# A change to a kernel

A Trainium2 kernel in raw Bass. Each change is traced through the code before it is run; then its result is given, and at the end why.

## The inputs

From the reference program:

~~~python
D_MODEL = 1024
BATCH = 1
SEQ = 512
DEPTH = 2
GRID_W = 64
CTX_LEN = 256
N_Q_HEADS = 8
N_KV_HEADS = 2
GROUP = N_Q_HEADS // N_KV_HEADS
HEAD_DIM = 64
ATTN_WIDTH = N_Q_HEADS * HEAD_DIM
KV_WIDTH = N_KV_HEADS * HEAD_DIM
CONV_WIDTH = D_MODEL - ATTN_WIDTH
IN_WIDTH = ATTN_WIDTH + 2 * KV_WIDTH + 2 * CONV_WIDTH
CONV_KERNEL = 31
CONV_PAD = CONV_KERNEL // 2
WINDOW = 128
BLOCK_Q = 128
SPAN = BLOCK_Q + 2 * WINDOW
D_FF = -(-8 * D_MODEL // (3 * 256)) * 256
ROPE_BASE = 10000.0
ROPE_HALF = HEAD_DIM // 2
ROPE_FREQS = HEAD_DIM // 4
EPS = 1e-6
NEG_INF = -1e30
SCALE = HEAD_DIM ** -0.5
kernel_name = "hybrid_swa_conformer_dit"
_drawn_inputs = setup_inputs
def setup_inputs(seed: int = 0) -> dict:
    key = jax.random.key(seed)
    ks = jax.random.split(key, 20)
    f32 = jnp.float32
    nrm = lambda k, shape, s: jax.random.normal(k, shape, f32) * s
    return {
        "x": nrm(ks[0], (BATCH, SEQ, D_MODEL), 1.0),
        "c": nrm(ks[1], (BATCH, D_MODEL), 1.0),
        "ctx": nrm(ks[2], (BATCH, CTX_LEN, D_MODEL), 1.0),
        "c_ctx": nrm(ks[3], (D_MODEL,), 1.0),
        "w_ada": nrm(ks[4], (DEPTH, D_MODEL, 6 * D_MODEL), D_MODEL ** -0.5),
        "b_ada": nrm(ks[5], (DEPTH, 6 * D_MODEL), 0.02),
        "g_mix": 1.0 + nrm(ks[6], (DEPTH, D_MODEL), 0.05),
        "w_in": nrm(ks[7], (DEPTH, D_MODEL, IN_WIDTH), D_MODEL ** -0.5),
        "attn_sink": nrm(ks[8], (DEPTH, N_Q_HEADS), 1.0),
        "w_dw": nrm(ks[9], (DEPTH, CONV_KERNEL, CONV_WIDTH), CONV_KERNEL ** -0.5),
        "b_dw": nrm(ks[10], (DEPTH, CONV_WIDTH), 0.02),
        "ln_g": 1.0 + nrm(ks[11], (DEPTH, CONV_WIDTH), 0.05),
        "ln_b": nrm(ks[12], (DEPTH, CONV_WIDTH), 0.02),
        "g_attn_out": 1.0 + nrm(ks[13], (DEPTH, ATTN_WIDTH), 0.05),
        "g_conv_out": 1.0 + nrm(ks[14], (DEPTH, CONV_WIDTH), 0.05),
        "w_out": nrm(ks[15], (DEPTH, D_MODEL, D_MODEL), D_MODEL ** -0.5),
        "g_ffn": 1.0 + nrm(ks[16], (DEPTH, D_MODEL), 0.05),
        "w_gate_up": nrm(ks[17], (DEPTH, D_MODEL, 2 * D_FF), D_MODEL ** -0.5),
        "w_down": nrm(ks[18], (DEPTH, D_FF, D_MODEL), D_FF ** -0.5),
        "g_final": 1.0 + nrm(ks[19], (D_MODEL,), 0.05),
    }
def setup_inputs(seed=0):
    import zlib
    import numpy as np
    out = dict(_drawn_inputs(seed))
    spreads = {}
    factors = {'attn_sink': 8.0, 'b_dw': 3.931, 'ln_b': 5.275}
    for name, (base, spread) in spreads.items():
        noise = np.random.default_rng([zlib.crc32(name.encode()), seed]).standard_normal(out[name].shape)
        drawn = base * np.exp(spread * noise) if base else spread * noise
        out[name] = __import__('jax').numpy.asarray(drawn.astype(out[name].dtype))
    for name, factor in factors.items():
        out[name] = (out[name] * factor).astype(out[name].dtype)
    return out
~~~

## The kernel

This version passes the check below. Parts that the changes do not touch are left out, as marked.

~~~python
import math
from contextlib import ExitStack
import numpy as np
import concourse.bass as bass
from concourse import mybir
F32, F32R, BF16 = mybir.dt.float32, mybir.dt.float32r, mybir.dt.bfloat16
ALU, ACT, AX = mybir.AluOpType, mybir.ActivationFunctionType, mybir.AxisListType
P = 128
D = 1024
DT = D // P
DEPTH = 2
N, L = 512, 256
T = N + L
TB, NB, LB = T // P, N // P, L // P
HEADS, KV, HD = 8, 2, 64
GRP = HEADS // KV
AW = HEADS * HD
CW = D - AW
CT = CW // P
TAPS = 31
PAD = TAPS // 2
# ... lines 22 to 33 left out
CC = N + PAD
# ... lines 35 to 81 left out
def hybrid_backbone(nc, xT, params, w_ada, w_conv, w_mix, w_out, w_gu, w_dn0, w_dn1, w_dn2,
                    rope, ident_in, masks_in, out):
    with ExitStack() as ctx:
        def sb(name, shape, dt=F32):
            return ctx.enter_context(nc.sbuf_tensor(name, shape, dt))
        def sem(name):
            return ctx.enter_context(nc.semaphore(name))
        x = sb("x", [P, DT, T])
        raw = [sb(f"raw{j}", [P, DT, P]) for j in range(2)]
        wH = [sb(f"w_high{j}", [P, DT, P], F32R) for j in range(2)]
        wL = [sb(f"w_low{j}", [P, DT, P], F32R) for j in range(2)]
# ... lines 93 to 100 left out
        ssum = sb("ssum", [P, T])
        sq = [sb(f"sq{j}", [P, T]) for j in range(2)]
        tmp = [sb(f"tmp{j}", [P, T]) for j in range(2)]
        act_out = sb("act_out", [P, T])
        rs = sb("inv_root", [P, T])
# ... lines 106 to 117 left out
        ident = sb("ident", [P, P])
        identb = sb("identb", [P, P], BF16)
        maskb = sb("maskb", [P, 2, P], BF16)
        mean_col = sb("mean_col", [P, 2])
        ones = sb("ones", [P, P])
        pick = sb("pick_stream", [P, 2, 32])
        per_tok = sb("per_tok", [P, 2, TB])
        mx = sb("row_max", [P, 4])
        marks = sb("marks", [P, 2])
        nmax = sb("neg_max", [P, 4])
        nsink = sb("nsink", [P, DEPTH, HEADS])
# ... lines 129 to 135 stand in the diff
            with ExitStack() as s:
                z = s.enter_context(nc.sbuf_tensor("z_padded", [P, CT, ZW], F32))
                cv = s.enter_context(nc.sbuf_tensor("conv", [P, CT, T], F32))
                K2 = s.enter_context(nc.sbuf_tensor("k_stacked", [P, KV, 2, T], F32R))
                Q2 = s.enter_context(nc.sbuf_tensor("q_stacked", [P, HEADS, T], F32R))
            with ExitStack() as s:
                conv_high = s.enter_context(nc.sbuf_tensor("conv_high", [P, CT, ZW], F32R))
                conv_low = s.enter_context(nc.sbuf_tensor("conv_low", [P, CT, T], F32R))
                s.enter_context(nc.sbuf_tensor("gap_k_stacked", [P, KV * 2 * T], F32))
                attn_high = s.enter_context(nc.sbuf_tensor("attn_high", [P, CT, T], F32R))
                attn_low = s.enter_context(nc.sbuf_tensor("attn_low", [P, CT, T], F32R))
            with ExitStack() as s:
                s.enter_context(nc.sbuf_tensor("gap_z_conv", [P, CT * (ZW + T)], F32))
                s.enter_context(nc.sbuf_tensor("gap_k", [P, KV * 2 * T + HEADS * T - 2 * SH * RW], F32))
# ... lines 150 to 152 left out
            with ExitStack() as s:
                s.enter_context(nc.sbuf_tensor("gap_conv", [P, CT * (ZW + T)], F32))
                ada_in_u = s.enter_context(nc.sbuf_tensor("ada_in_u", [P, AGW], F32))
            with ExitStack() as s:
                s.enter_context(nc.sbuf_tensor("gap_ff", [P, 2 * max(CHUNKS) * T + 16], F32))
                ada_in_ff = s.enter_context(nc.sbuf_tensor("ada_in_ff", [P, AGW], F32))
            with ExitStack() as s:
                s.enter_context(nc.sbuf_tensor("gap_line", [P, 8], F32))
# ... lines 161 to 168 left out
        with ExitStack() as s:
            prob = s.enter_context(nc.sbuf_tensor("prob", [P, 3, 5 * P], F32))
            V = s.enter_context(nc.sbuf_tensor("v_tokens", [P, TB, KV * HD], F32))
            s.enter_context(nc.sbuf_tensor("gap", [P, CT * HW - 5 * P * 3 - TB * KV * HD], F32))
            aT = s.enter_context(nc.sbuf_tensor("attn_out", [P, CT, T], F32))
            s.enter_context(nc.sbuf_tensor("gap2", [P, CT * (HW - T)], F32))
            PT = s.enter_context(nc.sbuf_tensor("probT", [P, 2, 5, GRP, P], F32))
        bank = ctx.enter_context(nc.psum_tensor("banks", [P, 8, 512], F32))
        wide = bank[:].rearrange("p b n -> p (b n)")
        ADA, SMALL, BC, PTB = 4, 5, 6, 4
        probs = [prob[:, 0, :], prob[:, 1, :], prob[:, 2, :], act_out[:, 0:5 * P]]
        def score_place(u, keys):
            at = 1024 * (u % 2) + (P if len(keys) == 5 else 0)
# ... lines 182 to 190 left out
        w_high, w_low = sem("w_high_ready"), sem("w_low_ready")
        gemm = sem("gemm_tile_done")
        slot_free = [sem(f"slot_read_out{j}") for j in range(2)]
        consts, cond_ok, casts_ok, nsink_ok = sem("constants_set"), sem("cond_ready"), sem("casts_ready"), sem("neg_sink_ready")
# ... lines 195 to 197 left out
        sum_ok, tok_mm, tok_root = sem("feature_sum_ready"), sem("token_mean_done"), sem("token_root_done")
        diag_ok, bc_ok = sem("diagonal_ready"), sem("stat_broadcast_done")
        sq_ok, sq_used = sem("square_ready"), sem("square_added")
        high_ok, h_ok, rs_ok = sem("h_high_ready"), sem("h_tile_ready"), sem("inv_root_ready")
# ... lines 202 to 213 left out
        ln_d, ln_y, ln_s = sem("conv_centred"), sem("conv_scaled"), sem("conv_silu_done")
        conv_sum, conv_hi, conv_lo = sem("conv_sum_ready"), sem("conv_high_ready"), sem("conv_low_ready")
# ... lines 216 to 220 left out
        def col(name, i, layer=0):
# ... lines 222 to 231 left out
        def product(slot, context):
            if context:
                return wide[:, 1024 * slot:1024 * slot + T], lambda ap: ap[:, 0:T]
            return bank[:, 2 * slot:2 * slot + 2, 0:N // 2], lambda ap: ap[:, 0:N].rearrange("p (h n) -> p h n", h=2)
        def gains(layer, which, context, k):
            return [(a, b, gain[:, layer, which, k, v:v + 1]) for a, b, v in streams(context)]
        def normal_from(layer, c):
            return DT if layer == 0 else PLAIN if c == 0 else 0
# ... lines 240 to 250 stand in the diff
                h_index[s] = n
                n += CT if s[1] == "an" else DT
        sq_index, n = {}, 0
        for l in range(DEPTH):
            for s, tiles in [("x", DT)] * (l == 0) + [("cn", CT), ("an", CT), ("oa", DT), ("dn2", DT)]:
                sq_index[l, s] = n
                n += tiles
        groups = [(l, q) for l in range(DEPTH) for q in range(len(queries(l)))]
        group_index = {g: i for i, g in enumerate(groups)}
        ADA_IN = {(0, "u"): 1, (0, "qkv"): 2, (0, "gu0"): 3, (0, "gu1"): 4, (0, "dn1"): 5}
        ON_PE = ("u", "qkv")
# ... lines 262 to 266 left out
        def ada_units(layer, name, block):
# ... lines 268 to 270 left out
            at = (0, 1, 1, 2, 2, 3, 3, 4) if name == "qkv" else [blocks // DT * k for k in range(DT)]
# ... lines 272 to 288 left out
        def _(sp):
# ... lines 290 to 297 left out
            def load_first(j):
                sp.dma_start(raw[j][:].rearrange("p k m -> p (k m)"), w_mix[0, j, 0]).then_inc(raw_in[j], 16)
# ... lines 300 to 310 left out
            for layer in range(DEPTH):
                for name, pairs, ktiles in PHASES:
# ... lines 313 to 319 left out
                    if (layer, name) in ADA_IN:
                        late = []
                        for i in range(pairs):
                            for j in range(2):
                                if base + i > 0:
                                    sp.wait_ge(w_low, 2 * (base + i) + j - 1)
# ... lines 326 to 331 left out
                    else:
                        with sp.Fori(0, pairs) as i:
                            for j in range(2):
                                sp.wait_ge(w_low, i * 2 + (2 * base + j - 1))
# ... lines 336 to 341 left out
        def _(pe):
            mm = nc.tensor.matmul
# ... lines 344 to 351 left out
            def ada_sum(g):
                pe.wait_ge(ada_read, DT * (g - 2))
                for v in range(2):
                    for q in range(4):
                        last = mm(bank[32 * q:32 * q + 32, ADA, :], pick[:, v, :], ada_sums[v][:, 512 * q:512 * q + 512],
                                  start=(v == 0), stop=(v == 1), tile_position=(0, 32 * q))
                last.then_inc(ada_mm, 1)
            def ada_turn(g):
                pe.wait_ge(ada_rowed, g + 1)
                for j in range(4):
# ... lines 362 to 368 stand in the diff
            def stat_tokens(key, blocks):
                sum_ready(key)
                width = mean_col[:, 0:1] if key[1] in ("n1", "n2") else mean_col[:, 1:2]
                for b in range(blocks):
                    last = mm(bank[:, SMALL, b:b + 1], ssum[:, P * b:P * b + P], width, start=True, stop=True)
                last.then_inc(tok_mm, 1)
            def stat_broadcast(key, blocks):
                if key[1] == "mean":
                    sum_ready(key)
                    pe.wait_ge(conv_ok, (CT - 1) * (key[0] + 1))
                    lat, con = ssum[:, 0:N], ssum[:, N:T]
                else:
                    pe.wait_ge(diag_ok, root_index[key] + 1)
                    if key[1] == "cn":
                        pe.wait_ge(a_ok, group_index[key[0], len(queries(key[0])) - 1] + 1)
                    if key[1] == "an":
                        pe.wait_ge(rs_ok, rs_index[key[0], "cn"] + 1)
# ... lines 386 to 390 left out
                last.then_inc(bc_ok, 1)
# ... lines 392 to 405 left out
            def gemm_block(layer, name, i, j, ktiles, rhsH, rhsL, cols, ready=None, after=()):
                pe.wait_ge(w_low, i * 2 + (2 * FIRST[layer, name] + j + 1))
# ... lines 408 to 410 left out
            def conv_tile(layer, k):
# ... lines 412 to 415 left out
                if k == 1:
                    pe.wait_ge(rs_ok, rs_index[layer, "n1"] + 1)
# ... lines 418 to 426 left out
            def last_gu(c):
                layer, name = 1, f"gu{c}"
                key = (layer, "n2")
                plain = normal_from(layer, c)
# ... lines 431 to 471 left out
            def out_phase(layer, name, blocks):
                high, low = (conv_high, conv_low) if name == "ob" else (attn_high, attn_low)
                for t in range(DT):
                    i, j, m = t // 4, t // 2 % 2, t % 2
                    if m == 0:
                        pe.wait_ge(w_low, 2 * (FIRST[layer, name] + i) + j + 1)
# ... lines 478 to 493 left out
            def attention(layer, blocks):
# ... lines 495 to 497 left out
                def scores(n):
# ... lines 499 to 512 left out
                    parts, at = [], first
# ... lines 514 to 526 left out
                def turn(n):
# ... lines 528 to 533 left out
                    for m in range(len(keys)):
                        last = nc.tensor.transpose(wide[:, 512 * PTB + P * m:512 * PTB + P * m + P],
                                                   probs[u % 4][:, P * m:P * m + P], ident[:])
                    last.then_inc(pt_ps, 1)
                def values(q, m):
                    g, b, keys = qs[q]
                    n = group_index[layer, q]
# ... lines 541 to 547 stand in the diff
                        last = mm(bank[HD * odd:HD * odd + HD, BC + n % 2, 0:2 * P], V[:, keys[m], HD * g:HD * g + HD],
                                  PT[:, n % 2, m, 2 * odd:2 * odd + 2, :].rearrange("p h q -> p (h q)"),
                                  start=(m == 0), stop=(m == len(keys) - 1), tile_position=(0, HD * odd))
# ... lines 551 to 553 left out
                gemm_block(layer, "qkv", 2, 1, DT, hH, hL, mod_cols(blocks == TB),
                           after=[(4, lambda: scores(0))])
                if turn_last:
                    ada_turn(ADA_IN[layer, "qkv"])
# ... lines 558 to 566 left out
                for n in range(len(order)):
# ... lines 568 to 570 left out
                    if n >= GRP:
                        q = n // GRP - 1
                        for m in range(len(qs[q][2])):
                            if m * GRP // len(qs[q][2]) == n % GRP:
# ... lines 575 to 585 stand in the diff
                    stat_tokens((0, "n1"), TB)
                elif k == 4:
                    stat_broadcast((0, "n1"), TB)
                else:
                    keep_busy(3)
            pe.wait_ge(const_in, 16)
            ada_turn(0)
            keep_busy(9)
            for layer in range(DEPTH):
# ... lines 595 to 617 left out
                            conv_tile(layer, CONV_AFTER["qkv", 2 * i + j])
                attention(layer, blocks)
                stat_tokens((layer, "cn"), blocks)
# ... lines 621 to 623 left out
                for c, tiles in enumerate(CHUNKS):
                    if layer:
                        last_gu(c)
                    else:
                        phase(layer, f"gu{c}", DT, hH, hL, mod_cols(context), (h_ok, h_index[layer, "n2"]) if c == 0 else None,
# ... lines 629 to 646 stand in the diff
            def square(series, layer, k, src):
                n = sq_index[layer, series] + k
                if n >= 2:
                    act.wait_ge(sq_used, n - 1)
                w = src.shape[-1]
                f(sq[n % 2][:, 0:w], src, ACT.Square).then_inc(sq_ok, 1)
            def root(key, blocks):
                act.wait_ge(tok_mm, root_index[key] + 1)
# ... lines 655 to 662 stand in the diff
                last.then_inc(high_ok, 1)
            def shift_high(layer, shift):
                for at in (N, HW - 2):
                    last = f(hH[:, :, at:at + 2], mod[:, layer, shift * DT:(shift + 1) * DT, :], ACT.Copy)
                last.then_inc(sh_high, 1)
            def ada_rows(g):
# ... lines 669 to 671 left out
                f(ada_row[g], bank[:, ADA, :], ACT.Copy).then_inc(ada_rowed, 1)
# ... lines 673 to 675 left out
            def conv_copy(layer, k, width):
                act.wait_ge(conv_mm, (CT - 1) * layer + k)
                f(cv[:, k, 0:width], wide[:, 512 * BC:512 * BC + width], ACT.Identity, bias=col("b_dw", k, layer))\
                    .then_inc(conv_ok, 1)
            def q_high(layer, t, width):
                head, j = 2 * (ROPE_INDEX[t] - 1), t % 2
                act.wait_ge(r_ok, 5 * layer + ROPE_INDEX[t] + 1)
# ... lines 683 to 698 stand in the diff
                order = [(q, i) for q in range(len(qs)) for i in range(GRP)]
                unit0 = GRP * group_index[layer, 0]
                def exponential(n):
# ... lines 702 to 710 left out
                def prob_turned(n):
# ... lines 712 to 717 left out
                    f(PT[:, group % 2, 0:w, i % 2 * 2 + i // 2, :],
                      wide[:, 512 * PTB:512 * PTB + P * w].rearrange("p (k q) -> p k q", k=w), ACT.Copy).then_inc(pt_ok, 1)
# ... lines 720 to 731 left out
            act.wait_ge(consts, 5)
            f(cond[:, :, 0:2], par[:, OFF["cond"]:OFF["cond"] + 2 * DT].rearrange("p (k v) -> p k v", v=2),
              ACT.Silu).then_inc(cond_ok, 1)
# ... lines 735 to 740 left out
            f(maskb[:].rearrange("p m t -> p (m t)"), act_out[:, 0:2 * P], ACT.Copy).then_inc(casts_ok, 1)
# ... lines 742 to 751 left out
            for layer in range(DEPTH):
# ... lines 753 to 772 left out
                def swish(k):
                    act.wait_ge(ln_y, CT * layer + k + 1)
                    f(cv[:, k, 0:width], z[:, k, 0:width], ACT.Silu, bias=col("ln_b", k, layer),
                      scale=col("ln_g", k, layer)).then_inc(ln_s, 1)
                early = CT - 1 if context else CT
                for t in range(V_TILE):
                    split_high(layer, "qkv", t // 2, t % 2)
                    if t == 1:
                        for k in range(CT):
                            act.wait_ge(ln_d, CT * layer + k + 1)
                            f(cv[:, k, 0:width], z[:, k, 0:width], ACT.Square).then_inc(dev_ok, 1)
# ... lines 784 to 790 stand in the diff
                        q_high(layer, t, width)
                    else:
                        act.wait_ge(r_ok, 5 * layer + 1)
                        for g in range(KV):
                            for half in range(2):
                                last = f(K2[HD * half:HD * half + HD, g, 0, :], tmp[0][HD * g:HD * g + HD, :], ACT.Copy)
# ... lines 797 to 805 left out
                act.wait_ge(slot_free[0], USES[layer, "qkv"] + 3)
# ... lines 807 to 816 left out
                for t in range(DT):
# ... lines 818 to 821 left out
                    if t == 5:
                        for k in range(CT):
                            act.wait_ge(an_ok, CT * layer + k + 1)
                            f(attn_high[:, k, 0:width], aT[:, k, 0:width], ACT.Copy).then_inc(high_ok, 1)
# ... lines 826 to 836 left out
                for c, tiles in enumerate(CHUNKS):
                    gu, dn = f"gu{c}", f"dn{c}"
                    ff = layer * FT + sum(CHUNKS[:c])
                    def gu_pair(i, first=False):
                        split_high(layer, gu, i, 0)
                        act.wait_ge(slot_free[0], i + (USES[layer, gu] + 1))
                        for a, b, v in streams(context):
                            last = f(act_out[:, a:b], tmp[0][:, a:b], ACT.Silu, bias=shifted[:, 0, v:v + 1])
                        last.then_inc(gate_ok, 1)
                        if first and (layer, gu) in SUM_IN:
                            ada_rows(SUM_IN[layer, gu])
                        split_high(layer, gu, i, 1)
                        act.wait_ge(ff_ok, i + (ff + 1))
                        f(ffH[layer][:, i, 0:width], tmp[1][:, 0:width], ACT.Copy).then_inc(ff_high, 1)
                    def normal_high(first, last):
                        for k in range(first, last):
                            act.wait_ge(hn_scaled, k + 1)
                            f(hn_high[:, k, :], hn[:, k % HN_RING, :], ACT.Identity,
                              bias=mod[:, layer, 3 * DT + k, 0:1]).then_inc(hn_hi, 1)
                    def gu_normal(i):
                        split_high(layer, gu, i, 0)
                        f(act_out[:, 0:N], bank[:, 0, 0:N], ACT.Silu).then_inc(slot_free[0], 1)
                        split_high(layer, gu, i, 1)
                        act.wait_ge(slot_free[1], i + (USES[layer, gu] + 1))
                        f(ffH[layer][:, i, 0:N], tmp[1][:, 0:N], ACT.Copy).then_inc(ff_high, 1)
                    if layer == 0:
                        gu_pair(0, first=True)
                        with act.Fori(1, tiles - 1) as i:
                            gu_pair(i)
                        gu_pair(tiles - 1)
                    else:
# ... lines 868 to 874 stand in the diff
                    def dn_pair(i, more=True, first=False):
                        for j in range(2):
                            if more:
                                split_high(layer, dn, i, j)
                            if first and j == 0 and (layer, dn) in SUM_IN:
                                ada_rows(SUM_IN[layer, dn])
                            if c == 2:
                                n, t = sq_index[layer, "dn2"], i * 2 + j
                                act.wait_ge(slot_free[j], i + (USES[layer, dn] + 1))
                                if layer + 1 < DEPTH:
                                    for a, b, v in streams(True):
                                        last = f(hH[:, t, hcols(a, b)], x[:, t, a:b], ACT.Copy,
                                                 scale=gain[:, layer + 1, 0, bass.ds(t, 1), v])
# ... lines 888 to 893 stand in the diff
                        shift_high(layer + 1, 0)
                    if c < 2:
                        dn_pair(0, first=True)
# ... lines 897 to 901 left out
                    dn_pair(PAIRS_OF[dn] - 1, more=(layer, c) != (DEPTH - 1, 2))
            root((DEPTH, "n1"), NB)
        @block.vector
        def _(dve):
            chain = Chain(dve, dve_self)
# ... lines 907 to 916 stand in the diff
                if k:
                    dve.wait_ge(sq_used, n)
                    tt(ssum[:, 0:width], ssum[:, 0:width], sq[n % 2][:, 0:width], ALU.add).then_inc(sq_used, 1)
                else:
                    nc.vector.tensor_copy(ssum[:, 0:width], sq[n % 2][:, 0:width]).then_inc(sq_used, 1)
            def sum_done(series, layer, tiles):
                dve.wait_ge(sq_used, sq_index[layer, series] + tiles)
                nc.vector.tensor_copy(marks[:, 0:1], ssum[:, 0:1]).then_inc(sum_ok, 1)
            def diagonal(key, blocks):
                n = root_index[key] + 1
# ... lines 927 to 944 left out
            def scale_product(slot, context):
                src, like = product(slot, context)
                nc.vector.tensor_copy(shifted[:, slot, :], shift_cols(slot))
                tt(like(tmp[slot]), src, like(rs), ALU.mult).then_inc(slot_free[slot], 1)
# ... lines 949 to 1000 left out
            def attention(layer, width, context):
# ... lines 1002 to 1015 left out
                def add_sink(n):
                    u, c = unit0 + n, (unit0 + n) % 4
                    dve.wait_ge(exp_ok, u + 1)
                    tt(psums[:, c:c + 1], psums[:, c:c + 1], esink[:, c:c + 1], ALU.add).then_inc(sink_ok, 1)
# ... lines 1020 to 1028 left out
                def group_out(q):
                    (g, b, _), n = qs[q], group_index[layer, q]
                    dve.wait_ge(pv_ok, n + 1)
                    nc.vector.tensor_copy(aT[:, 2 * g:2 * g + 2, P * b:P * b + P],
                                          bank[:, BC + n % 2, 0:2 * P].rearrange("p (h q) -> p h q", h=2)).then_inc(a_ok, 1)
# ... lines 1034 to 1036 left out
                ada_after(layer, "qkv")
                for n in range(-3, len(order)):
# ... lines 1039 to 1042 left out
                    if 0 <= n + 2 < len(order):
                        invert(n + 2)
                    if n + 4 < len(order):
# ... lines 1046 to 1059 stand in the diff
                    if n % GRP == 0 and n >= 2 * GRP:
                        group_out(n // GRP - 2)
                group_out(len(qs) - 2)
                group_out(len(qs) - 1)
            def rope_product(layer, t, context):
                dve.wait_ge(gemm, 2 * USES[layer, "qkv"] + t + 1)
                if t == 2:
                    dve.wait_ge(k_low, layer + 1)
                elif t > 2:
                    dve.wait_ge(q_ok, CT * layer + t - 2)
                scale_product(t % 2, context)
            def rope_turn(layer, t, context, parts=(0, 1, 2, 3)):
# ... lines 1072 to 1074 left out
                if 0 in parts:
                    if layer + t:
                        dve.wait_ge(r_ok, 5 * layer + ROPE_INDEX[t])
                    dve.wait_ge(slot_free[j], USES[layer, "qkv"] + t // 2 + 1)
# ... lines 1079 to 1088 left out
                if 3 in parts:
                    tt(r[:, 0:N], r[:, 0:N], rot[:, 0:N], ALU.add).then_inc(r_ok, 1)
            def q_low(layer, t, width, parts=(0, 1)):
# ... lines 1092 to 1095 left out
                if 1 in parts:
                    tt(Q2[0:HD, head + 1, 0:width], tmp[j][HD:P, 0:width], f32(Q2[HD:P, head + 1, 0:width]),
                       ALU.subtract).then_inc(q_ok, 1)
            dve.wait_ge(par_in, 16)
            for layer in range(DEPTH):
                o = layer * LAYER_COLS + OFF["sink"]
                ts(nsink[:, layer, :], par[:, o:o + HEADS], -1.0, None, ALU.mult).then_inc(nsink_ok, 1)
# ... lines 1103 to 1105 left out
            def first_low(j):
                dve.wait_ge(w_high, j + 1)
                tt(wL[j][:], raw[j][:], f32(wH[j][:]), ALU.subtract).then_inc(w_low, 1)
            dve.wait_ge(const_in, 16)
            dve.wait_ge(nsink_ok, DEPTH)
# ... lines 1111 to 1118 left out
            for layer in range(DEPTH):
# ... lines 1120 to 1124 left out
                dve.wait_ge(rs_ok, rs_index[layer, "n1"] + 1)
                def taps(first, last):
                    if first == 0:
                        dve.wait_ge(zpad, layer + 1)
                    for j in range(first, last):
                        for a, b, v in streams(context):
                            at = (CC if v else 0) + j
# ... lines 1132 to 1140 left out
                def u_pair(i):
# ... lines 1142 to 1153 left out
                    for a, b, v in streams(context):
                        at = PAD if a == 0 else CC + PAD
# ... lines 1156 to 1163 left out
                for t in range(V_TILE):
                    if t == 1:
                        dve.wait_ge(bc_ok, stat_index[layer, "mean"] + 1)
                        for k in range(CT):
                            for a, b, _v in streams(context):
                                last = stt(out=z[:, k, a:b], in0=wide[:, 512 * BC + a:512 * BC + b], scalar=-1.0 / CW,
# ... lines 1170 to 1175 stand in the diff
                    if t == 2:
                        diagonal((layer, "var"), blocks)
                    rope_turn(layer, t, context or t == 0)
                    if t == 0:
                        dve.wait_ge(qk_high, 5 * layer + 1)
                        for g in range(KV):
                            own = slice(HD * g, HD * g + HD)
                            last = tt(K2[own, g, 1, :], tmp[0][own, :], f32(K2[own, g, 0, :]), ALU.subtract)
# ... lines 1184 to 1190 left out
                dve.wait_ge(tok_mm, root_index[layer, "cn"] + 1)
# ... lines 1192 to 1194 left out
                dve.wait_ge(rs_ok, rs_index[layer, "cn"] + 1)
                for t in range(DT):
# ... lines 1197 to 1201 left out
                    if t == 4:
                        dve.wait_ge(bc_ok, stat_index[layer, "an"] + 1)
                        for k in range(CT):
                            stt(out=aT[:, k, 0:width], in0=aT[:, k, 0:width], scalar=col("g_attn", k, layer),
                                in1=wide[:, 512 * BC:512 * BC + width], op0=ALU.mult, op1=ALU.mult).then_inc(an_ok, 1)
                    if t == 6:
                        for k in range(CT):
                            dve.wait_ge(high_ok, h_index[layer, "an"] + k + 1)
                            tt(attn_low[:, k, 0:width], aT[:, k, 0:width], f32(attn_high[:, k, 0:width]),
                               ALU.subtract).then_inc(h_ok, 1)
# ... lines 1212 to 1227 left out
                dve.wait_ge(rs_ok, rs_index[layer, "n2"] + 1)
                for c, tiles in enumerate(CHUNKS):
                    gu, dn = f"gu{c}", f"dn{c}"
                    ff = layer * FT + sum(CHUNKS[:c])
                    def gu_pair(i, between=None):
                        dve.wait_ge(gemm, i * 2 + (2 * USES[layer, gu] + 1))
                        scale_product(0, context)
                        split_low(layer, gu, i, 0)
                        if between is not None:
                            between()
                        if isinstance(i, int):
                            for u in ada_units(layer, gu, 2 * i):
                                ada_multiply(u)
                        dve.wait_ge(gemm, i * 2 + (2 * USES[layer, gu] + 2))
                        scale_product(1, context)
                        split_low(layer, gu, i, 1)
                        dve.wait_ge(slot_free[1], i + (USES[layer, gu] + 1))
                        dve.wait_ge(gate_ok, i + (gates_before(layer, "gu") + sum(CHUNKS[:c]) + 1))
                        for a, b, v in streams(context):
                            last = stt(out=tmp[1][:, a:b], in0=tmp[1][:, a:b], scalar=shifted[:, 1, v:v + 1],
                                       in1=act_out[:, a:b], op0=ALU.add, op1=ALU.mult)
                        last.then_inc(ff_ok, 1)
                        dve.wait_ge(ff_high, i + (ff + 1))
                        tt(ffL[layer][:, i, 0:width], tmp[1][:, 0:width], f32(ffH[layer][:, i, 0:width]), ALU.subtract)\
                            .then_inc(ff_low, 1)
                        dve.wait_ge(ff_low, i + (ff + 1))
                    def normal_product(first, last):
                        for k in range(first, last):
                            if k >= HN_RING:
                                dve.wait_ge(hn_ok, k - HN_RING + 1)
                            stt(out=hn[:, k % HN_RING, :], in0=x[:, k, 0:N], scalar=gain[:, layer, 1, k, 0:1],
                                in1=rs[:, 0:N], op0=ALU.mult, op1=ALU.mult).then_inc(hn_scaled, 1)
                    def normal_low(first, last):
                        for k in range(first, last):
                            dve.wait_ge(hn_hi, k + 1)
                            stt(out=hn_low[:, k, :], in0=hn[:, k % HN_RING, :], scalar=mod[:, layer, 3 * DT + k, 0:1],
                                in1=f32(hn_high[:, k, :]), op0=ALU.add, op1=ALU.subtract).then_inc(hn_ok, 1)
                    def gu_normal(i):
                        split_low(layer, gu, i, 0)
                        dve.wait_ge(gemm, i * 2 + (2 * USES[layer, gu] + 2))
                        dve.wait_ge(slot_free[0], i + (USES[layer, gu] + 1))
                        tt(tmp[1][:, 0:N], bank[:, 2, 0:N], act_out[:, 0:N], ALU.mult).then_inc(slot_free[1], 1)
                        split_low(layer, gu, i, 1)
                        dve.wait_ge(ff_high, i + (ff + 1))
                        tt(ffL[layer][:, i, 0:N], tmp[1][:, 0:N], f32(ffH[layer][:, i, 0:N]), ALU.subtract).then_inc(ff_low, 1)
                        dve.wait_ge(ff_low, i + (ff + 1))
# ... lines 1274 to 1283 stand in the diff
                    apart = 0 if layer else tiles - 1 if (layer, gu) in ADA_IN else 1
                    for i in range(apart):
                        gu_pair(i)
                        if i == 0 and (layer, gu) in SUM_IN:
                            ada_columns(SUM_IN[layer, gu])
                    if layer == 0 and apart < tiles - 1:
                        with dve.Fori(apart, tiles - 1) as i:
                            gu_pair(i)
                    if layer == 0:
                        gu_pair(tiles - 1)
                    def dn_pair(i, more=True):
                        for j in range(2):
# ... lines 1296 to 1303 left out
                            if c == 2:
                                if layer + 1 < DEPTH:
                                    dve.wait_ge(high_ok, t + (h_index[layer + 1, "n1"] + 1))
                                    for a, b, v in streams(True):
                                        last = stt(out=hL[:, t, hcols(a, b)], in0=x[:, t, a:b],
# ... lines 1309 to 1314 stand in the diff
                                tt(ssum[:, 0:width], ssum[:, 0:width], sq[j][:, 0:width], ALU.add).then_inc(sq_used, 1)
                    if c == 2:
                        if layer + 1 < DEPTH:
                            shift_low(layer + 1, 0)
                        chain.link(nc.vector.memset(ssum[:, 0:width], 0.0))
# ... lines 1320 to 1322 left out
                        if i == 0 and (layer, dn) in SUM_IN:
                            ada_columns(SUM_IN[layer, dn])
                    if apart < PAIRS_OF[dn] - 1:
# ... lines 1326 to 1332 stand in the diff
            for k in range(DT):
                stt(out=x[:, k, 0:N], in0=x[:, k, 0:N], scalar=col("g_final", k), in1=wide[:, 512 * BC:512 * BC + N],
                    op0=ALU.mult, op1=ALU.mult).then_inc(y_ok, 1)
        @block.gpsimd
        def _(pool):
            chain = Chain(pool, pool_self)
            nc.gpsimd.memset(cond[:], 0.0).then_inc(consts, 1)
            nc.gpsimd.memset(eps[:], EPS).then_inc(consts, 1)
            nc.gpsimd.memset(ones[:], 1.0).then_inc(consts, 1)
            nc.gpsimd.memset(pick[:], 0.0).then_inc(consts, 1)
            pool.wait_ge(consts, 4)
# ... lines 1344 to 1346 left out
            nc.gpsimd.memset(mean_col[:, 1:2], 1.0 / CW).then_inc(consts, 1)
# ... lines 1348 to 1365 left out
            for layer in range(DEPTH):
# ... lines 1367 to 1383 left out
                pool.wait_ge(conv_ok, (CT - 1) * layer + 1)
                chain.link(nc.gpsimd.tensor_tensor(ssum[:, 0:w], cv[:, 0, 0:w], cv[:, 1, 0:w], ALU.add))
                pool.wait_ge(conv_ok, (CT - 1) * layer + 2)
# ... lines 1387 to 1404 stand in the diff
                pool.wait_ge(dev_ok, CT * layer + 3)
# ... lines 1406 to 1416 stand in the diff
def ktiles_after(layer, name, i):
    p = FIRST[layer, name] + (i if isinstance(i, int) else 0) + 1
# ... lines 1419 to 1424 left out
def conv_blocks(w):
    taps = np.zeros((DEPTH, TG * SH, CW), np.float32)
# ... lines 1427 to 1444 left out
    return rope, np.eye(P, dtype=np.float32), masks
def kernel(**inputs):
# ... lines 1447 to 1459 left out
    q_k_v, half = AW + 2 * KV * HD, AW + 2 * KV * HD + CW
# ... lines 1461 to 1486 left out
~~~

## The check

Each version is built for the chip and then run in the instruction-level simulator with its race detector on. The run must end, and the outputs must be finite and agree with the reference within bounds. A version can fail by a data race, a semaphore race, a deadlock, NaN or inf, wrong values, a read of memory that it has not written, or a refusal by the build. The simulator fills memory that was never written with NaN and refuses most reads of bytes that still belong to an earlier tile.

## Change 1, to the kernel above

~~~diff
--- before.py
+++ after.py
@@ -129,7 +129,7 @@
         esink = sb("esink", [P, 4])
         psums = sb("psums", [P, 4])
         eps = sb("eps", [P, 1])
-        sum_mark = sb("sum_mark", [P, 1])
+        sb("gap_mark", [P, 1])
         with ExitStack() as h_scope:
             hH = h_scope.enter_context(nc.sbuf_tensor("h_high", [P, DT, HW], F32R))
             hL = h_scope.enter_context(nc.sbuf_tensor("h_low", [P, DT, HW], F32R))
@@ -240,11 +240,11 @@
         def shift_cols(slot):
             return bank[:, 2 * slot + 1, L:L + 2]
         STATS = [(l, s) for l in range(DEPTH) for s in ("n1", "mean", "var", "cn", "an", "n2")] + [(DEPTH, "n1")]
-        sum_index = {s: i for i, s in enumerate([s for s in STATS if s[1] in ("n1", "an", "n2")])}
-        conv_sum_index = {s: i for i, s in enumerate([s for s in STATS if s[1] in ("mean", "var", "cn")])}
+        sum_index = {s: i for i, s in enumerate([s for s in STATS if s[1] in ("n1", "cn", "an", "n2")])}
+        conv_sum_index = {s: i for i, s in enumerate([s for s in STATS if s[1] in ("mean", "var")])}
         stat_index = {s: i for i, s in enumerate(STATS)}
         root_index = {s: i for i, s in enumerate([s for s in STATS if s[1] != "mean"])}
-        rs_index = {s: i for i, s in enumerate([s for s in STATS if s[1] not in ("mean", "an")])}
+        rs_index = {s: i for i, s in enumerate([s for s in STATS if s[1] not in ("mean", "var", "an")])}
         h_index, n = {}, 0
         for s in STATS[:-1]:
             if s[1] in ("n1", "an", "n2"):
@@ -362,7 +362,7 @@
                     last = nc.tensor.transpose(bank[:, SMALL, P * j:P * j + P], ada_row[g][:, P * j:P * j + P], ident[:])
                 last.then_inc(ada_tr, 1)
             def sum_ready(key):
-                if key[1] in ("mean", "var", "cn"):
+                if key[1] in ("mean", "var"):
                     pe.wait_ge(conv_sum, conv_sum_index[key] + 1)
                 else:
                     pe.wait_ge(sum_ok, sum_index[key] + 1)
@@ -541,7 +541,7 @@
                     if m == 0:
                         pe.wait_ge(pt_ok, GRP * (n + 1))
                         if q == 0:
-                            pe.wait_ge(rs_ok, rs_index[layer, "var"] + 1)
+                            pe.wait_ge(ln_y, CT * (layer + 1))
                         if n >= 2:
                             pe.wait_ge(a_ok, n - 1)
                     for odd in range(2):
@@ -575,11 +575,11 @@
                                 values(q, m)
                 for m in range(len(qs[-1][2])):
                     values(len(qs) - 1, m)
-            pe.wait_ge(consts, 5)
-            pe.wait_ge(cond_ok, 1)
             def keep_busy(n):
                 for _ in range(n):
                     mm(bank[:, 3, 0:2 * P], ones[:], cond[:].rearrange("p k v -> p (k v)"), start=True, stop=True)
+            pe.wait_ge(consts, 5)
+            pe.wait_ge(cond_ok, 1)
             for k in range(DT):
                 ada_unit((0, k))
                 if k == 2:
@@ -629,18 +629,33 @@
                               (layer, "n2") if c == 0 else None, blocks)
                     phase(layer, f"dn{c}", tiles, ffH[layer], ffL[layer], tok_cols(context, False),
                           (ff_low, layer * FT + sum(CHUNKS[:c])))
-            stat_tokens((DEPTH, "n1"), NB)
+            last_sq = sq_index[DEPTH - 1, "dn2"] + DT
+            keep_busy(4)
+            pe.wait_ge(sq_used, last_sq - 1)
+            for b in range(NB):
+                mm(bank[:, SMALL, b:b + 1], ssum[:, P * b:P * b + P], mean_col[:, 0:1], start=b == 0, stop=False,
+                   skip_group_check=True)
+            keep_busy(2)
+            pe.wait_ge(sq_ok, last_sq)
+            for b in range(NB):
+                last = mm(bank[:, SMALL, b:b + 1], sq[(DT - 1) % 2][:, P * b:P * b + P], mean_col[:, 0:1], start=False,
+                          stop=b == NB - 1, skip_group_check=True)
+            last.then_inc(tok_mm, 1)
+            keep_busy(4)
             stat_broadcast((DEPTH, "n1"), NB)
         @block.scalar
         def _(act):
             f = nc.scalar.activation
-            def split_high(layer, name, i, j):
+            def split_high(layer, name, i, j, half=None):
                 step = 4 if name in ("oa", "ob") else 2
                 done = 2 * USES[layer, name] + (2 * j + 2 if step == 4 else j + 1)
                 act.wait_ge(gemm, i * step + done)
                 act.wait_ge(raw_in[j], i * 16 + 16 * (FIRST[layer, name] + 2))
                 k = ktiles_after(layer, name, i)
-                f(wH[j][:, 0:k, :], raw[j][:, 0:k, :], ACT.Copy).then_inc(w_high, 1)
+                at = slice(0, k) if half is None else slice(k // 2 * half, k // 2 * (half + 1))
+                last = f(wH[j][:, at, :], raw[j][:, at, :], ACT.Copy)
+                if half in (None, 1):
+                    last.then_inc(w_high, 1)
             def first_high(j):
                 act.wait_ge(raw_in[j], 16)
                 f(wH[j][:], raw[j][:], ACT.Copy).then_inc(w_high, 1)
@@ -655,8 +670,7 @@
                 f(per_tok[:, 0, 0:blocks], bank[:, SMALL, 0:blocks], ACT.Sqrt, bias=eps[:]).then_inc(tok_root, 1)
             def copy_root(key, width):
                 act.wait_ge(bc_ok, stat_index[key] + 1)
-                to = sq[1] if key[1] == "var" else rs
-                f(to[:, 0:width], wide[:, 512 * BC:512 * BC + width], ACT.Copy).then_inc(rs_ok, 1)
+                f(rs[:, 0:width], wide[:, 512 * BC:512 * BC + width], ACT.Copy).then_inc(rs_ok, 1)
             def high(k, src, scales):
                 for a, b, scale in scales:
                     last = f(hH[:, k, hcols(a, b)], src[:, a:b], ACT.Copy, scale=scale)
@@ -683,16 +697,16 @@
                 f(Q2[0:HD, head, 0:width], tmp[j][0:HD, 0:width], ACT.Copy)
                 f(Q2[HD:P, head + 1, 0:width], tmp[j][HD:P, 0:width], ACT.Copy).then_inc(qk_high, 1)
             def conv_norm(layer, n, width):
-                if n in (20, 21):
-                    split_high(layer, "qkv", 2, n - 20)
+                if n in (9, 10, 11, 12):
+                    split_high(layer, "qkv", 2, (n - 9) // 2, (n - 9) % 2)
                 elif n == 8:
                     q_high(layer, LAST_Q, width)
-                elif n in (9, 10, 11, 12):
-                    k = n - 9
+                elif n in (13, 14, 16, 17):
+                    k = (13, 14, 16, 17).index(n)
                     act.wait_ge(ln_s, CT * layer + k + 1)
                     square("cn", layer, k, cv[:, k, 0:width])
-                elif n in (13, 14, 15, 16):
-                    k = n - 13
+                elif n in (18, 19, 20, 21):
+                    k = n - 18
                     f(conv_high[:, k, 0:width], cv[:, k, 0:width], ACT.Copy, scale=col("g_conv", k, layer)).then_inc(conv_hi, 1)
             def attention(layer, width):
                 qs = queries(layer)
@@ -784,7 +798,6 @@
                     if t == 2:
                         root((layer, "var"), blocks)
                     if t == 3:
-                        copy_root((layer, "var"), width)
                         for k in range(early):
                             swish(k)
                     if t:
@@ -868,7 +881,7 @@
                         plain = normal_from(layer, c)
                         for i in range(plain):
                             gu_pair(i)
-                            normal_high(*((0, 3), (3, 6), (6, 8))[i])
+                            normal_high(*((0, 3), (3, DT), (DT, DT))[i])
                         with act.Fori(plain, tiles - 1) as i:
                             gu_normal(i)
                         gu_normal(tiles - 1)
@@ -888,6 +901,8 @@
                                     last.then_inc(high_ok, 1)
                                 act.wait_ge(sq_used, i * 2 + (n + j - 1))
                                 f(sq[j][:, 0:width], x[:, t, 0:width], ACT.Square).then_inc(sq_ok, 1)
+                    if c == 2 and layer + 1 == DEPTH:
+                        f(esink[:, 0:1], eps[:], ACT.Sqrt)
                     if c == 2 and layer + 1 < DEPTH:
                         act.wait_ge(ada_cols, AG * (layer + 1) + 1)
                         act.wait_ge(gemm, 2 * USES[layer, "dn2"])
@@ -907,10 +922,13 @@
             tt, stt, ts = nc.vector.tensor_tensor, nc.vector.scalar_tensor_tensor, nc.vector.tensor_scalar
             def f32(ap):
                 return ap.bitcast(F32)
-            def split_low(layer, name, i, j):
+            def split_low(layer, name, i, j, half=None):
                 dve.wait_ge(w_high, i * 2 + (2 * FIRST[layer, name] + j + 3))
                 k = ktiles_after(layer, name, i)
-                tt(wL[j][:, 0:k, :], raw[j][:, 0:k, :], f32(wH[j][:, 0:k, :]), ALU.subtract).then_inc(w_low, 1)
+                at = slice(0, k) if half is None else slice(k // 2 * half, k // 2 * (half + 1))
+                last = tt(wL[j][:, at, :], raw[j][:, at, :], f32(wH[j][:, at, :]), ALU.subtract)
+                if half in (None, 1):
+                    last.then_inc(w_low, 1)
             def add_square(series, layer, k, width):
                 n = sq_index[layer, series] + k
                 dve.wait_ge(sq_ok, n + 1)
@@ -1046,14 +1064,24 @@
                         neg_max(n + 4)
                     if 0 <= n + 2 < len(order):
                         divide(n + 2)
-                    if n in (22, 23):
-                        split_low(layer, "qkv", 2, n - 22)
+                    if n in (12, 13, 14, 16):
+                        part = (12, 13, 14, 16).index(n)
+                        split_low(layer, "qkv", 2, part // 2, part % 2)
+                    if n == 15:
+                        m = sq_index[layer, "cn"]
+                        dve.wait_ge(tok_mm, root_index[layer, "var"] + 1)
+                        dve.wait_ge(sq_ok, m + 2)
+                        tt(ssum[:, 0:width], sq[m % 2][:, 0:width], sq[(m + 1) % 2][:, 0:width], ALU.add).then_inc(sq_used, 2)
+                    if n in (18, 19):
+                        add_square("cn", layer, n - 16, width)
+                    if n == 20:
+                        sum_done("cn", layer, CT)
                     if n in (1, 3, 5, 7):
                         rope_turn(layer, LAST_Q, context, (n // 2,))
                     if n in (9, 10):
                         q_low(layer, LAST_Q, width, (n - 9,))
-                    if n in (17, 18, 19, 20):
-                        k = n - 17
+                    if n in (22, 23, 24, 25):
+                        k = n - 22
                         dve.wait_ge(conv_hi, CT * layer + k + 1)
                         stt(out=conv_low[:, k, 0:width], in0=cv[:, k, 0:width], scalar=col("g_conv", k, layer),
                             in1=f32(conv_high[:, k, 0:width]), op0=ALU.mult, op1=ALU.subtract).then_inc(conv_lo, 1)
@@ -1170,6 +1198,11 @@
                                            in1=cv[:, k, a:b], op0=ALU.mult, op1=ALU.add)
                             last.then_inc(ln_d, 1)
                     rope_product(layer, t, context or t == 0)
+                    if t == 3:
+                        dve.wait_ge(bc_ok, stat_index[layer, "var"] + 1)
+                        for k in range(CT):
+                            tt(z[:, k, 0:width], z[:, k, 0:width], wide[:, 512 * BC:512 * BC + width], ALU.mult)\
+                                .then_inc(ln_y, 1)
                     split_low(layer, "qkv", t // 2, t % 2)
                     if t > 1:
                         q_low(layer, t - 1, width)
@@ -1274,10 +1307,8 @@
                     if layer:
                         plain = normal_from(layer, c)
                         for i in range(plain):
-                            gu_pair(i, (lambda: normal_low(0, 3), lambda: normal_low(3, 6))[i - 1] if i else None)
-                            normal_product(*((0, 3), (3, 6), (6, 8))[i])
-                        if plain:
-                            normal_low(6, 8)
+                            gu_pair(i, (lambda: normal_low(0, 3), lambda: normal_low(3, DT))[i - 1] if i else None)
+                            normal_product(*((0, 3), (3, DT), (DT, DT))[i])
                         with dve.Fori(plain, tiles - 1) as i:
                             gu_normal(i)
                         gu_normal(tiles - 1)
@@ -1309,6 +1340,8 @@
                                                    scalar=gain[:, layer + 1, 0, bass.ds(t, 1), v],
                                                    in1=f32(hH[:, t, hcols(a, b)]), op0=ALU.mult, op1=ALU.subtract)
                                     last.then_inc(h_ok, 1)
+                                if not more and j == 1:
+                                    break
                                 n = sq_index[layer, "dn2"]
                                 dve.wait_ge(sq_ok, i * 2 + (n + j + 1))
                                 dve.wait_ge(sq_used, i * 2 + (n + j))
@@ -1326,7 +1359,7 @@
                         with dve.Fori(apart, PAIRS_OF[dn] - 1) as i:
                             dn_pair(i)
                     dn_pair(PAIRS_OF[dn] - 1, more=(layer, c) != (DEPTH - 1, 2))
-                    if c == 2:
+                    if c == 2 and layer + 1 < DEPTH:
                         sum_done("dn2", layer, DT)
             diagonal((DEPTH, "n1"), NB)
             dve.wait_ge(bc_ok, stat_index[DEPTH, "n1"] + 1)
@@ -1387,18 +1420,6 @@
                 chain.link(nc.gpsimd.tensor_tensor(ssum[:, 0:w], ssum[:, 0:w], cv[:, 2, 0:w], ALU.add))
                 pool.wait_ge(conv_ok, (CT - 1) * layer + 3)
                 nc.gpsimd.tensor_tensor(ssum[:, 0:w], ssum[:, 0:w], cv[:, 3, 0:w], ALU.add).then_inc(conv_sum, 1)
-                def sum_squares(series):
-                    n = sq_index[layer, series]
-                    pool.wait_ge(sq_ok, n + 2)
-                    nc.gpsimd.tensor_tensor(ssum[:, 0:w], sq[n % 2][:, 0:w], sq[(n + 1) % 2][:, 0:w], ALU.add)\
-                        .then_inc(sq_used, 2)
-                    for k in (2, 3):
-                        pool.wait_ge(sq_ok, n + k + 1)
-                        pool.wait_ge(sq_used, n + k)
-                        nc.gpsimd.tensor_tensor(ssum[:, 0:w], ssum[:, 0:w], sq[(n + k) % 2][:, 0:w], ALU.add)\
-                            .then_inc(sq_used, 1)
-                    pool.wait_ge(sq_used, n + 4)
-                    nc.gpsimd.tensor_copy(sum_mark[:], ssum[:, 0:1]).then_inc(conv_sum, 1)
                 pool.wait_ge(bc_ok, stat_index[layer, "mean"] + 1)
                 pool.wait_ge(dev_ok, CT * layer + 2)
                 chain.link(nc.gpsimd.tensor_tensor(ssum[:, 0:w], cv[:, 0, 0:w], cv[:, 1, 0:w], ALU.add))
@@ -1406,11 +1427,6 @@
                 chain.link(nc.gpsimd.tensor_tensor(ssum[:, 0:w], ssum[:, 0:w], cv[:, 2, 0:w], ALU.add))
                 pool.wait_ge(dev_ok, CT * layer + 4)
                 nc.gpsimd.tensor_tensor(ssum[:, 0:w], ssum[:, 0:w], cv[:, 3, 0:w], ALU.add).then_inc(conv_sum, 1)
-                pool.wait_ge(rs_ok, rs_index[layer, "var"] + 1)
-                for k in range(CT):
-                    nc.gpsimd.tensor_tensor(z[:, k, 0:w], z[:, k, 0:w], sq[1][:, 0:w], ALU.mult).then_inc(ln_y, 1)
-                pool.wait_ge(tok_mm, root_index[layer, "var"] + 1)
-                sum_squares("cn")
                 for t in range(DT):
                     pool.wait_ge(slot_free[t % 2], USES[layer, "ob"] + t // 2 + 1)
                     nc.gpsimd.tensor_tensor(x[:, t, 0:w], x[:, t, 0:w], tmp[t % 2][:, 0:w], ALU.add).then_inc(x_added, 1)
~~~

### Trace

1. Hunks in order.
- `sum_mark` becomes `gap_mark`, a gap of the same size bound to no variable.
- `sum_index` gains cn, `conv_sum_index` loses cn, and `rs_index` loses var. `sum_ready` follows.
- `values` waits on `ln_y` instead of `rs_ok`.
- `keep_busy` is defined two lines earlier.
- The final token statistic is accumulated in bank SMALL from `ssum` and `sq[1]`, with `keep_busy` writes to bank 3.
- `split_high` and `split_low` gain halves.
- `copy_root` for var is gone.
- `conv_norm` and the DVE attention loop are rescheduled.
- normal groups become (0,3), (3,8), (8,8).
- ACT writes `esink` once near the end.
- DVE scales z out of BC at t == 3.
- The last DVE square add and last `sum_done` are skipped.
- Pool loses `sum_squares` and the z scaling.

2. Semaphore indices. `sum_index` is now n1=0, cn=1, an=2, n2=3, and layer 1's n1=4. DVE calls `sum_done` once each in that order; the new call is at n == 20, before "an". `conv_sum_index` is mean 0, var 1, mean 2, var 3. Pool now increments `conv_sum` twice a layer, which agrees. `rs_ok` gets three increments a layer (n1, cn, n2), matching `rs_index`. All three closed by count.

3. Is z safe for the DVE scaling? DVE wrote z at t == 1 (`ln_d`). ACT squares it into cv (`dev_ok`), Pool sums (`conv_sum`), and PE makes tokens and the broadcast (`bc_ok`). DVE waits `bc_ok` at `stat_index[layer, "var"] + 1`. That chain covers both its own earlier z write and ACT's z reads. The operand is one SBUF tensor and one PSUM tensor on VectorE; the Trainium skill's PSUM page allows at most one PSUM tensor input, so it is legal. The output is 32-bit in SBUF.

4. Who next overwrites BC (banks 6 and 7)? `values` does at q == 0, m == 0, after `pe.wait_ge(ln_y, CT * (layer + 1))`: 4 in layer 0, 8 in layer 1. DVE posts four a layer, each after its read of BC. Closed.

5. Can DVE's wait at t == 3 close a cycle? It comes before `split_low(t=3)`, which feeds gemm block 5, the block inside `attention`. DVE's `diagonal` for var is at t == 2 and ACT's `root` at t == 2, both earlier. ACT at t == 3 does `split_high` first, then `swish` waits `ln_y`, and DVE needs nothing from ACT after that split before `ln_y`. A cycle needs PE to issue the var broadcast behind block 5's wait on `w_low`; that call is in left-out lines, and no printed line places it there.

6. `swish` writes cv over the squared deviations. Pool's reads of them precede `conv_sum`, hence `bc_ok` and `ln_y`. Ordered. The var root no longer sits in `sq[1]`, which only frees it.

7. k is `ktiles_after`; for the phase after qkv it is 8 by the tile counts, so the halves cover everything. Only half 1 increments. Half 0 precedes it on the same engine, and the skill states ScalarE and VectorE queues are strict FIFO. ACT finishes j=0 at n = 10 and DVE consumes at 12 and 13. ACT finishes j=1 at 12 and DVE consumes at 14 and 16. `w_low` still rises one per slot.

8. The cn squares, m = `sq_index`. ACT n=13 waits `sq_used` ≥ m-1 and n=14 waits m. Both are met by the previous series. DVE n=15 waits `sq_ok` m+2, then adds both buffers and raises `sq_used` to m+2. ACT n=16 needs m+1, and n=17 needs m+2. DVE n=18 calls `add_square(..., 2)`: `sq_ok` m+3, `sq_used` m+2. n=19 does k=3, and n=20 waits m+4. Does the lag of one iteration deadlock? ACT n=8 already waits on rope part 3 at DVE n=7, and DVE n=15 needs only ACT n=14, whose printed waits point backwards. The loop bodies around them are partly left out. Layer 1 has 8 groups × 4 = 32 units, so n=25 is reached.

9. `ssum` at n=15: Pool's var sum wrote it and PE read it. `tok_mm` at root_index var + 1 orders both. The later "an" overwrite is behind `tok_mm` for cn.

10. conv_high shares z's bytes and conv_low shares cv's. ACT reads cv for squares at 13 to 17 and for `conv_high` at 18 to 21. DVE writes conv_low at 22 to 25 after `conv_hi` k+1. ACT writes conv_high after its own swish, ordered by `ln_s`. Closed.

11. Pool's removed waits: its next work waits on `slot_free` for "ob" and touches x and tmp only. `ssum` and `sq` are no longer read there.

12. hn ring. DVE now issues `normal_product(3, 8)` after `normal_low(0, 3)`, so `hn_ok` = 3. For k=7 the wait is `hn_ok` ≥ 8 - HN_RING. It is met for HN_RING ≥ 5; with 3 or 4 DVE would wait on its own later work. Before, 3 would have sufficed. The definition is left out, so this remains open. With a ring large enough, `normal_low(3, 8)` in pair 2 follows ACT's `normal_high(3, 8)` after ACT's pair 1, so nothing cycles there.

13. Final statistic. DVE adds tiles 0 to 6 of dn2, giving `sq_used` = last_sq - 1. `break` fires only for `more=False`, j == 1, i.e. layer 1's last pair. ACT still squares tile 7 into `sq[1]`, waiting `sq_used` ≥ n+6, and raises `sq_ok` to last_sq. PE reads `ssum` after the first wait and `sq[(8 - 1) % 2]` = `sq[1]` after the second. Nothing later rewrites either before PE is done, since `root` waits `tok_mm`.

14. Flags in SMALL: b=0 has start=True and clears the whole bank's bits; b=1..3 find clear bits and overwrite. The second pass has start=False and accumulates on all four columns. Per the PSUM page that is the sound idiom. keep_busy(2) clears bank 3 only.

15. Does `keep_busy(4)` race with the DVE read of dn2's last product (slot 1, banks 2 and 3)? It writes bank 3, columns 0 to 255, with no printed wait. If `tok_cols(False, False)` used the halved layout of `product`, DVE could be reading bank 3. The halving serves 512 + 2 shift columns; dn has no shift columns and 512 fp32 fit bank 2 alone, as `gu_normal` reads `bank[:, 2, 0:N]`. `tok_cols` and the DVE reader are left out, so this is not settled.

16. `esink` write: its DVE readers finished in attention, long before gemms that depend on them. eps was set at the start.

17. Weighing. No fault follows from the printed lines. The open points are bank 3 at the end (a race), HN_RING (a hang) and the place of the var broadcast (a hang). The riskiest new printed access is the in-place z scaling from BC, closed by the `bc_ok` wait before it and the `ln_y` wait in `values`. The forecast is a pass, with those three left as the risk.

Verdict before the run: it passes the check (chance of passing: 66 in 100).

### Result

The version passed the check.

## Why change 1 passed

A near version read memory that it had not written, or went out of bounds:

~~~text
RuntimeError: Attempt to read data for sbuf tensor conv (id: 51) accessed memory that's potentially conflicting with
  - conv_low (line 143, 
~~~

From that version to this one (the hunks that bear on the fault; one other is left out):

~~~diff
--- before.py
+++ after.py
@@ -698,15 +698,14 @@
                 f(Q2[HD:P, head + 1, 0:width], tmp[j][HD:P, 0:width], ACT.Copy).then_inc(qk_high, 1)
             def conv_norm(layer, n, width):
-                if n in (17, 18, 19, 20):
-                    split_high(layer, "qkv", 2, (n - 17) // 2, (n - 17) % 2)
+                if n in (9, 10, 11, 12):
+                    split_high(layer, "qkv", 2, (n - 9) // 2, (n - 9) % 2)
                 elif n == 8:
                     q_high(layer, LAST_Q, width)
-                elif n in (23, 24, 25, 26):
-                    k = n - 23
+                elif n in (13, 14, 16, 17):
+                    k = (13, 14, 16, 17).index(n)
                     act.wait_ge(ln_s, CT * layer + k + 1)
                     square("cn", layer, k, cv[:, k, 0:width])
-                elif n in (10, 11, 12, 13):
-                    k = n - 10
-                    act.wait_ge(ln_s, CT * layer + k + 1)
+                elif n in (18, 19, 20, 21):
+                    k = n - 18
                     f(conv_high[:, k, 0:width], cv[:, k, 0:width], ACT.Copy, scale=col("g_conv", k, layer)).then_inc(conv_hi, 1)
             def attention(layer, width):
@@ -1081,6 +1081,6 @@
                     if n in (9, 10):
                         q_low(layer, LAST_Q, width, (n - 9,))
-                    if n in (14, 15, 16, 17):
-                        k = n - 14
+                    if n in (22, 23, 24, 25):
+                        k = n - 22
                         dve.wait_ge(conv_hi, CT * layer + k + 1)
                         stt(out=conv_low[:, k, 0:width], in0=cv[:, k, 0:width], scalar=col("g_conv", k, layer),
~~~

`conv_low` has the shape `[P, CT, T]` and sits behind `conv_high` of the shape of `z`, so each of its tiles covers the same tile of `cv`. By this overlay in the code, every read of `cv[:, k]` by another instruction must come before DVE writes `conv_low[:, k]`.

In this version ACT squares `cv` at n = 13, 14, 16, 17 and makes `conv_high` at 18 to 21. DVE writes `conv_low` at 22 to 25, each behind `dve.wait_ge(conv_hi, CT * layer + k + 1)`. That increment sits on a later ACT instruction than all four squares, and the Trainium skill's PSUM page calls the ScalarE queue strict FIFO. DVE also meets `sq_ok` for the last two squares at n = 18 and 19.

The near version made `conv_high` at 10 to 13, wrote `conv_low` at 14 to 17, and squared `cv` only at 23 to 26. There `conv_hi` covered none of these squares, and with these loop trips they came after the overwrite. The message names a read of `conv` conflicting with `conv_low`; it does not name the reader, which is likely the first square. On a chip those squares would likely take residuals instead of the SiLU output that `swish` left in `cv`; not run.

The trace in hindsight. The forecast was right. Step 10 decided it: it named the shared bytes and the order of squares 13 to 17, `conv_high` 18 to 21 and `conv_low` 22 to 25, though its final ranking put the z scaling first.

Steps 5, 8, 12 and 15 rested in part on left-out lines and said so; step 7 took the tile count from one. In the simulator, the pass settles that the var broadcast closes no cycle, that `HN_RING` lets k = 7 through with `hn_ok` at 3 (so at least 5), and that `keep_busy(4)` on bank 3 met no reported conflict. It settles nothing about the chip.

To carry over. When readers of a buffer are moved to other loop trips and a second tensor overlays it, list every read of the overlaid bytes by another instruction and check that what the overlaying write waits for covers all of them, not only the read that the wait was made for.
